# A change to a kernel

A Trainium2 kernel in Tile. Each change is traced through the code before it is run; then its result is given, and at the end why.

## The inputs

From the reference program:

~~~python
D_MODEL = 1024
BATCH = 1
SEQ = 512
DEPTH = 1
GDN_HEADS = 8
GDN_DK = 128
GDN_DV = 128
GDN_CONV = 4
GDN_CHUNK = 64
DIL_PATTERN = ((128, 1), (512, 4), (2048, 16))
DIL_HEADS_PER_GROUP = 4
DIL_HD = 128
DIL_BLOCK = 128
N_EXPERTS = 64
TOP_K = 8
N_GROUPS = 8
TOPK_GROUPS = 4
D_EXPERT = 256
D_SHARED = 256
ROUTE_SCALE = 2.5
MOE_TOKEN_BLOCK = 512
EPS = 1e-6
GDN_QK_W = GDN_HEADS * GDN_DK
GDN_V_W = GDN_HEADS * GDN_DV
N_DIL_GROUPS = len(DIL_PATTERN)
DIL_HEADS = N_DIL_GROUPS * DIL_HEADS_PER_GROUP
DIL_W = DIL_HEADS * DIL_HD
DIL_OUT_W = DIL_HEADS_PER_GROUP * DIL_HD
SPLIT_WIDTHS = (GDN_QK_W, GDN_QK_W, GDN_V_W, GDN_V_W, GDN_HEADS, GDN_HEADS,
                DIL_W, DIL_W, DIL_W, D_MODEL, D_MODEL)
IN_W = sum(SPLIT_WIDTHS)
SPLIT_OFFSETS = tuple(sum(SPLIT_WIDTHS[:i + 1]) for i in range(len(SPLIT_WIDTHS) - 1))
kernel_name = "hybrid_gdn_dilated_moe_adaln"
_drawn_inputs = setup_inputs
def setup_inputs(seed: int = 0) -> dict:
    key = jax.random.key(seed)
    ks = jax.random.split(key, 24)
    L, D, E = DEPTH, D_MODEL, N_EXPERTS
    nrm = lambda k, shape, scale: jax.random.normal(k, shape, jnp.float32) * scale
    dt = jnp.exp(jax.random.uniform(ks[7], (L, GDN_HEADS), jnp.float32, math.log(1e-3), math.log(1e-1)))
    return {
        "x": nrm(ks[0], (BATCH, SEQ, D), 1.0),
        "c": nrm(ks[1], (BATCH, D), 1.0),
        "w_ada": nrm(ks[2], (L, D, 6 * D), 0.5 * D ** -0.5),
        "b_ada": nrm(ks[3], (L, 6 * D), 0.02),
        "g_mix": 1.0 + nrm(ks[4], (L, D), 0.05),
        "w_in": nrm(ks[5], (L, D, IN_W), D ** -0.5),
        "gdn_conv_w": nrm(ks[6], (L, GDN_CONV, 2 * GDN_QK_W + GDN_V_W), 0.5),
        "gdn_a_log": jnp.log(jax.random.uniform(ks[8], (L, GDN_HEADS), jnp.float32, 1.0, 16.0)),
        "gdn_dt_bias": dt + jnp.log(-jnp.expm1(-dt)),
        "gdn_norm_g": 1.0 + nrm(ks[9], (L, GDN_DV), 0.05),
        "dil_q_norm_g": 1.0 + nrm(ks[10], (L, DIL_HD), 0.05),
        "dil_k_norm_g": 1.0 + nrm(ks[11], (L, DIL_HD), 0.05),
        "w_up_gdn": nrm(ks[12], (L, GDN_V_W, D), GDN_V_W ** -0.5),
        "w_up_dil": nrm(ks[13], (L, DIL_OUT_W, D), DIL_OUT_W ** -0.5),
        "w_out": nrm(ks[14], (L, D, D), D ** -0.5),
        "g_ffn": 1.0 + nrm(ks[15], (L, D), 0.05),
        "w_router": nrm(ks[16], (L, D, E), D ** -0.5),
        "router_bias": nrm(ks[17], (L, E), 0.01),
        "w_exp_gate": nrm(ks[18], (L, E, D, D_EXPERT), D ** -0.5),
        "w_exp_up": nrm(ks[19], (L, E, D, D_EXPERT), D ** -0.5),
        "w_exp_down": nrm(ks[20], (L, E, D_EXPERT, D), D_EXPERT ** -0.5),
        "w_sh_gate": nrm(ks[21], (L, D, D_SHARED), D ** -0.5),
        "w_sh_up": nrm(ks[22], (L, D, D_SHARED), D ** -0.5),
        "w_sh_down": nrm(ks[23], (L, D_SHARED, D), D_SHARED ** -0.5),
    }
def setup_inputs(seed=0):
    import zlib
    import numpy as np
    out = dict(_drawn_inputs(seed))
    spreads = {}
    factors = {'gdn_norm_g': 3.615, 'dil_q_norm_g': 8.0, 'dil_k_norm_g': 7.662}
    for name, (base, spread) in spreads.items():
        noise = np.random.default_rng([zlib.crc32(name.encode()), seed]).standard_normal(out[name].shape)
        drawn = base * np.exp(spread * noise) if base else spread * noise
        out[name] = __import__('jax').numpy.asarray(drawn.astype(out[name].dtype))
    for name, factor in factors.items():
        out[name] = (out[name] * factor).astype(out[name].dtype)
    return out
~~~

## The kernel

This version passes the check below. Parts that the changes do not touch are left out, as marked.

~~~python
from contextlib import ExitStack
import concourse.bass as bass
import concourse.tile as tile
from concourse import mybir
# ... lines 5 to 12 stand in the diff
AF = mybir.ActivationFunctionType
ALU = mybir.AluOpType
AX = mybir.AxisListType
PSUM = bass.MemoryType.PSUM
DRAM = bass.MemoryType.DRAM
P = 128
T = 512
D = 1024
KD = D // P
NT = T // P
EPS = 1e-6
H = 8
# ... lines 25 to 35 stand in the diff
class Fixed:
    def __init__(self, tiles):
        self.tiles = tiles
        self.turn = {tag: 0 for tag in tiles}
    def tile(self, shape, dt, name=None, tag=None, bufs=None):
        ts = self.tiles[tag]
        self.turn[tag] += 1
        return ts[(self.turn[tag] - 1) % len(ts)]
def take(pool, specs):
    tiles = {}
    for tag, (shape, dt, bufs) in specs.items():
        tiles[tag] = []
        for _ in range(bufs):
            t = pool.tile(shape, dt, name="fx", tag=tag, bufs=bufs)
            tiles[tag].append(t)
    return Fixed(tiles)
class Builder:
    def __init__(self, ctx, tc, A, out, dbg=None, stop=None):
# ... lines 54 to 56 left out
        self.ring = ctx.enter_context(tc.tile_pool(name="ring", bufs=2))
        self.dram = ctx.enter_context(tc.tile_pool(name="scratch", bufs=1, space=DRAM))
# ... lines 59 to 62 left out
    def ps_tp(self):
        t = self.psum.tile([P, 512], F32, name="ps_tp", tag="tp", bufs=2)
        return t
# ... lines 66 to 74 left out
    def split8(self, src, kd, n, pool_half=False):
# ... lines 76 to 79 left out
        for j in range(2):
# ... lines 81 to 84 left out
            eng = nc.gpsimd if pool_half and j else nc.vector
# ... lines 86 to 107 left out
    def constants(self):
# ... lines 109 to 111 left out
        self.pw = c.tile([P, 2], F32, name="pw")
# ... lines 113 to 122 left out
        th = c.tile([P, KD], F32, name="cth")
        nc.scalar.activation(th, cc, AF.Tanh, scale=0.5)
        nc.vector.scalar_tensor_tensor(th, th, 1.0, cc, op0=ALU.add, op1=ALU.mult)
# ... lines 126 to 137 left out
        ps = self.ps_tp()
# ... lines 139 to 157 left out
    def ada_block(self, c0):
        nc = self.nc
        w = self.ada_load(c0)
        acc = self.ring.tile([P, 256], F32, name="acc", tag="acc", bufs=2)
# ... lines 162 to 165 left out
    def ada_columns(self, pool, idx, ps):
        nc = self.nc
        for b in range(4):
# ... lines 169 to 179 left out
            acc = self.ada_block(idx * D + b * 256)
# ... lines 181 to 183 left out
    def ada_rows(self, b):
        nc = self.nc
        idx, bb = 2 + b // 4, b % 4
        acc = self.ada_block(idx * D + bb * 256)
# ... lines 188 to 198 left out
    def input_stage(self, pool):
# ... lines 200 to 219 left out
        def adar():
            if turn[0] % 4 == 1:
                two.append(pool.tile([P, 2048], F32, name="adar", tag="ekq", bufs=2))
            return two[-1][:, 0:1024] if turn[0] % 4 == 1 else two[-1][:, 1024:2048]
        two = []
# ... lines 225 to 239 left out
        for k in range(KD):
            xk = xnT[k // 4][:, k % 4, :]
            eng = nc.gpsimd if k % 3 == 2 else nc.vector
# ... lines 243 to 254 left out
        ps = self.ps_mm()
# ... lines 256 to 315 left out
    def conv_silu(self, pool, ps, col, out):
# ... lines 317 to 322 left out
        th = pool.tile([P, T], F32, name="cth2", tag="cth2", bufs=1)
        nc.scalar.activation(th, y, AF.Tanh)
        nc.vector.scalar_tensor_tensor(out, th, 1.0, y, op0=ALU.add, op1=ALU.mult)
# ... lines 326 to 405 left out
        ps = self.ps_tp()
# ... lines 407 to 412 left out
    def gdn_solve(self, pool):
# ... lines 414 to 427 left out
        self.tb = self.dram.tile([P, 32, 32], F32, name="tb")
# ... lines 429 to 468 left out
    def gdn_recur(self, pool, pair):
# ... lines 470 to 473 left out
        for c in range(NT):
            cs = slice(c * P, (c + 1) * P)
            for hh in range(HALF):
                h = hd0 + hh
                u = hh * NT + c
                if c:
# ... lines 480 to 485 left out
                    qs = pool.tile([P, P], F32, name="qs", tag="qs", bufs=2)
# ... lines 487 to 512 left out
        for hh in range(HALF):
            k2 = pool.tile([P, NT], F32, name="k2", tag="k2", bufs=2)
            m = pool.tile([P, NT], F32, name="mo", tag="mo", bufs=2)
# ... lines 516 to 523 left out
            ov = self.vn[:, hh * NT : (hh + 1) * NT, :]
            nc.vector.tensor_tensor(ov, ov, m[:, :, None].to_broadcast([P, NT, P]), op=ALU.mult)
    def gdn(self, dq0):
        nc, tc = self.nc, self.tc
        with tc.tile_pool(name="gdn", bufs=1, side="right", reuse_waits="tile") as pool:
# ... lines 529 to 543 left out
    def gdn_z(self, pool, dq0, pair):
# ... lines 545 to 558 left out
        for hh in range(HALF):
            ov = self.vn[:, hh * NT : (hh + 1) * NT, :]
# ... lines 561 to 564 left out
    def dil_project(self, pq, g, pr):
        nc = self.nc
        res, later = [], []
# ... lines 568 to 578 left out
        def turn(kind, dst, i2, qn):
# ... lines 580 to 582 left out
            ov = dst.rearrange("p h (i t) -> p i h t", t=P)[:, i2 * 2 : i2 * 2 + 2]
# ... lines 584 to 611 left out
    def dil_attend(self, pool, g, pr, qT, kT, vv):
# ... lines 613 to 616 left out
        for i2 in range(2 if g else NT):
            sc = pool.tile([P, 512], F32, name="sc", tag="sc", bufs=2)
            ps = self.ps_sm()
            if g:
                xs = slice(i2 * 4, i2 * 4 + 4)
                s3 = sc.rearrange("p (x t) -> p x t", t=P)
# ... lines 623 to 629 left out
            else:
                xs = slice(i2 * 2, i2 * 2 + 2)
                lo = P if i2 == 0 else 0
                s3 = sc.rearrange("p (x t) -> p x t", t=256)[:, :, lo:256]
# ... lines 634 to 677 left out
        nc.gpsimd.iota(r4, pattern=[[0, 4], [1, 32]], base=0, channel_multiplier=0)
        nc.gpsimd.iota(rp, pattern=[[0, 4], [0, 32]], base=0, channel_multiplier=1)
# ... lines 680 to 721 left out
    def dil_mix(self, pool, pr):
# ... lines 723 to 726 left out
        for hf in range(2):
            xs = slice(4 * hf, 4 * hf + 4)
            eng = nc.vector if hf else nc.gpsimd
# ... lines 730 to 733 left out
        w0, = self.dil_weights(pool, "n", [st[0], so[1], so[2]], (0,))
# ... lines 735 to 764 left out
    def dilated(self, ypool, dq0):
# ... lines 766 to 768 left out
        first = self.dil_project(dq0, 0, 0)
        with tc.tile_pool(name="dil", bufs=1, side="right", reuse_waits="tile") as pool:
# ... lines 771 to 826 left out
    def meta_constants(self, late):
# ... lines 828 to 831 left out
        self.wr = [late.tile([P, KD, E], F32R, name="wr%d" % s, tag="wr%d" % s, bufs=1) for s in range(2)]
        nc.scalar.copy(self.wr[0], wr)
        nc.vector.tensor_sub(self.wr[1], wr, self.wr[0].bitcast(F32))
        self.rb = c.tile([P, E], F32, name="rb")
# ... lines 836 to 841 left out
        onesb = c.tile([P, P], BF16, name="onesb")
        nc.vector.memset(onesb, 1.0)
        self.onesb = onesb
        self.strict = c.tile([P, P], BF16, name="strict")
        nc.vector.tensor_tensor(self.strict, self.incl, self.ident, op=ALU.subtract)
        io = c.tile([P, P], I32, name="io")
        nc.gpsimd.iota(io, pattern=[[1, P]], base=0, channel_multiplier=0)
        self.iota = c.tile([P, P], F32, name="iota")
        nc.vector.tensor_copy(self.iota, io)
        self.iota1 = c.tile([P, P], BF16, name="iota1")
        nc.vector.tensor_scalar_add(self.iota1, self.iota, 1.0)
        self.rows = c.tile([P, NT], I32, name="rows")
        nc.gpsimd.iota(self.rows, pattern=[[P, NT]], base=0, channel_multiplier=1)
        self.ipf = c.tile([P, 1], F32, name="ipf")
        nc.vector.tensor_copy(self.ipf, self.rows[:, 0:1])
        self.pad = c.tile([P, 1], F32, name="pad")
# ... lines 858 to 872 stand in the diff
        self.pre2 = c.tile([P, NT + 1, 2, NPAIR], BF16, name="pre2")
# ... lines 874 to 896 stand in the diff
    def route(self, a, b):
        nc, n = self.nc, b - a
        th = self.thr[:, a:b]
        sel4 = self.ring.tile([P, NT, E], F32, name="r_sel", tag="row", bufs=2)
        g8 = self.ring.tile([P, NT, 8, 8], F32, name="r_g8", tag="row", bufs=2)
        sel = sel4[:, 0:n]
        nc.vector.scalar_tensor_tensor(sel, th, 0.5, self.rb[:, None, :].to_broadcast([P, n, E]), op0=ALU.mult,
# ... lines 904 to 917 left out
        nb = ng.rearrange("p i g -> p (i g)")[:, :, None].to_broadcast([P, n * 8, 8])
# ... lines 919 to 924 left out
        mask = self.maskb[:, a:b]
        nc.vector.tensor_tensor(mask, rep[:, 0:n], sel, op=ALU.not_equal)
        for i in range(a, b):
            nc.vector.tensor_tensor(self.pre[:, i + 1, :], self.pre[:, i, :], self.maskb[:, i, :], op=ALU.add)
        nc.vector.tensor_scalar(th, th, 1.0, 1e-30, op0=ALU.add, op1=ALU.max)
        for i in range(n):
            nc.vector.scalar_tensor_tensor(self.comb[:, a + i], th[:, i], 1.0, mask[:, i], op0=ALU.mult, op1=ALU.mult,
# ... lines 932 to 934 left out
        nc.vector.tensor_tensor(self.comb[:, a:b], self.comb[:, a:b], sm[:, :, 0:1].to_broadcast([P, n, E]),
                                op=ALU.mult)
    def split3(self, dst, src, r):
        nc = self.nc
        nc.vector.tensor_copy(dst[0], src)
        nc.vector.tensor_tensor(r, src, dst[0], op=ALU.subtract)
        nc.vector.tensor_copy(dst[1], r)
        nc.vector.tensor_tensor(r, r, dst[1], op=ALU.subtract)
# ... lines 943 to 955 stand in the diff
        pc = self.ps_tp()
        nc.tensor.matmul(pc[0:E, 0:1], self.pre[:, NT, :], self.onesb[:, 0:1], start=True, stop=True)
        nc.tensor.matmul(pc[0:E, 1 : 1 + E], self.onesb[:, 0:E], self.pre[:, NT, :], start=True, stop=True)
        kc, kr = self.keyc, self.keyr
        nc.vector.scalar_tensor_tensor(kc, pc[0:E, 0:1], 64.0, kc, op0=ALU.mult, op1=ALU.add)
# ... lines 961 to 972 stand in the diff
        pt = self.ps_tp()
        for i in range(NT):
            self.transpose(pt[0:E, i * P : (i + 1) * P], self.comb[:, i, :])
        nc.scalar.copy(ct, pt[0:E].rearrange("e (i t) -> e i t", t=P))
# ... lines 977 to 983 stand in the diff
        nc.vector.tensor_single_scalar(mk, w4, 0.0, op=ALU.not_equal)
        nc.vector.tensor_tensor(mk[:, :, 0], mk[:, :, 0], mk[:, :, 1], op=ALU.is_gt)
    def pair_rows(self):
        nc, c, mk = self.nc, self.meta, self.mk
        n2 = 2 * NPAIR
        pre = self.pre2
        for i in range(NT):
            nc.vector.tensor_tensor(pre[:, i + 1], pre[:, i], mk[:, i], op=ALU.add)
        po = self.ps_tp()
        o = po[:, 0 : NT * n2]
        o4 = o.rearrange("p (i s q) -> p i s q", i=NT, s=2)
        flat = lambda x: x.rearrange("p i s q -> p (i s q)")
        nc.tensor.matmul(o, self.strict, flat(mk), start=True, stop=False)
        nc.tensor.matmul(o, self.onesb, flat(pre[:, 0:NT]), start=False, stop=True)
        cnt = po[:, NT * n2 : NT * n2 + n2]
        nc.tensor.matmul(cnt, self.onesb, pre[:, NT].rearrange("p s q -> p (s q)"), start=True, stop=True)
        u = self.sp3
        nc.vector.scalar_tensor_tensor(u, o4, 1.0, mk, op0=ALU.add, op1=ALU.mult)
        pos = self.posm[:, :, 0:NPAIR]
        cb = cnt[:, NPAIR:n2]
        nc.vector.tensor_tensor(pos, mk[:, :, 0], cb[:, None, :].to_broadcast([P, NT, NPAIR]), op=ALU.mult)
        nc.vector.tensor_tensor(pos, pos, u[:, :, 0], op=ALU.add)
        nc.vector.tensor_tensor(pos, pos, u[:, :, 1], op=ALU.add)
# ... lines 1007 to 1016 stand in the diff
            s = slice(j * 1024, j * 1024 + 1024)
            raw = self.raw4()
            nc.sync.dma_start(raw, src[:, s])
            nc.scalar.copy(hi[:, s], raw)
            nc.vector.tensor_sub(lo[:, s], raw, hi[:, s].bitcast(F32))
        return hi, lo
    def output_stage(self, late, ypool, dq0):
# ... lines 1024 to 1043 left out
        for b in range(2):
            cs = slice(b * 256, b * 256 + 256)
            for j in range(2):
                ks = slice(4 * j, 4 * j + 4)
# ... lines 1048 to 1084 left out
        def turn(i):
# ... lines 1086 to 1089 left out
            else:
                xh, xl = [[late.tile([P, 4, P], F32R, name="xs", tag="gt%d" % s, bufs=2) for _ in range(2)]
                          for s in range(2)]
            for kk in range(2):
                pt = self.ps_mm() if i % 2 else self.ps_tp()
# ... lines 1095 to 1098 left out
                nc.scalar.copy(xh[kk], p3)
                nc.vector.tensor_sub(xl[kk], p3, xh[kk].bitcast(F32))
            xs[i] = lambda s, k: (xh, xl)[s][k // 4][:, k % 4, :]
        def router(i):
            lg = self.ps_sm()
            self.mm3(lg[:, 0:E], xs[i], lambda s, k: self.wr[s][:, k, :], KD)
            self.hold = nc.scalar.activation(self.thr[:, i], lg[:, 0:E], AF.Tanh, scale=0.5).ins
        ths = {}
        def shared_up(i):
            au = self.ps_sm()
            for a in range(2):
                self.mm3(au[:, a * 256 : a * 256 + 256], xs[i],
                         lambda s, k: sgu[a][s][:, k * 256 : k * 256 + 256], KD)
            ths[i] = self.gated(((self.meta, "sh_t", 2),), au, 1.0)
        def shared_down(i):
            hh = self.turned((None, (late, "sh_h", 1), (late, "sh_l", 1)), ths[i])
            y = dq0.tile([P, D], F32, name="ysh", tag="dv", bufs=1) if i % 2 else wt.rearrange("p n t -> p (n t)")
            for n in range(2):
                ps = self.ps_mm()
                self.mm3(ps, lambda s, k: hh[s][:, k, :],
                         lambda s, k: sd[s][:, k * D + n * 512 : k * D + n * 512 + 512], 2)
                cs = slice(n * 512, n * 512 + 512)
                nc.vector.tensor_mul(y[:, cs], ps, self.gt2[:, cs])
            self.scatter(self.rows[:, i : i + 1], y)
# ... lines 1123 to 1126 left out
        ring8 = lambda: [self.ring.tile([P, 2048], F32R, name=tag, tag=tag, bufs=2) for tag in ("hi8", "lo8")]
# ... lines 1128 to 1140 left out
        shared_up(0)
        turn(2)
        router(1)
        turn(3)
        router(2)
        router(3)
        self.route(0, NT)
        shared_up(1)
        shared_down(0)
        self.positions()
# ... lines 1151 to 1157 stand in the diff
            self.pair_weights()
            shared_up(3)
            self.pair_rows()
        def rest():
            xl = late.tile([P, 4, 4, P], F32R, name="xl", tag="mT00", bufs=1)
            self.fx.tiles["xl"] = [xl[:, x] for x in range(4)]
            rx = late.tile([P, 2, 1024], F32, name="rx", tag="mT01", bufs=1)
# ... lines 1165 to 1173 stand in the diff
        nc = self.nc
        p, tag, bufs = pools[0]
        th = p.tile([P, 256], F32, name="sw_t", tag=tag, bufs=bufs)
        self.gate_ins = [nc.scalar.activation(th, au[:, 0:256], AF.Silu).ins,
                         nc.vector.scalar_tensor_tensor(th, th, comb, au[:, 256:512], op0=ALU.mult, op1=ALU.mult).ins]
        return th
    def turned(self, pools, th):
        nc = self.nc
        ps = self.ps_sm()
        for j in range(2):
            self.transpose(ps[:, j * P : (j + 1) * P], th[:, j:256:2])
# ... lines 1185 to 1189 left out
        self.turn_ins = [nc.scalar.copy(hi, p3).ins, nc.vector.tensor_sub(lo, p3, hi.bitcast(F32)).ins]
        return hi, lo
    def slot(self, ps, col, eng, iota):
        nc = self.nc
        oh = self.ring.tile([P, NT, P], BF16, name="oh", tag="row", bufs=2)
        for i in range(NT):
            eng.tensor_scalar(oh[:, i, :], iota, col(i)[0], None, op0=ALU.is_equal)
        def sums():
            for i in range(NT):
# ... lines 1199 to 1238 stand in the diff
        nc.vector.tensor_tensor(m[:, :, 0], m[:, :, 0], m[:, :, 1], op=ALU.add)
        nc.vector.scalar_tensor_tensor(m[:, :, 0], m[:, :, 2], self.npad, m[:, :, 0], op0=ALU.mult, op1=ALU.add)
        nc.vector.tensor_scalar(idx, m[:, :, 0], self.pad, None, op0=ALU.add)
        w = m[:, :, 3:9].rearrange("p k (s x) -> p k s x", x=3)
        nc.vector.tensor_tensor(cmb, w[:, :, :, 0], w[:, :, :, 1], op=ALU.add)
        nc.vector.tensor_tensor(cmb, cmb, w[:, :, :, 2], op=ALU.add)
    def expert_tiles(self, late, dq0):
# ... lines 1246 to 1251 left out
        sw = [late.tile([P, 2, 2, P], F32R, name="sw%d" % x, tag="wr%d" % x, bufs=1) for x in range(2)]
        self.fx = Fixed({"xh": [late.tile([P, 4, P], F32R, name="xh", tag="gt%d" % (x // 2), bufs=2) for x in range(4)],
                         "xl": [], "sw_h": [sw[0][:, x] for x in range(2)], "sw_l": [sw[1][:, x] for x in range(2)]})
        self.fx.turn["xl"] = 0
        self.xg = []
        for tag in ("dq", "dk"):
            x = dq0.tile([P, D], F32, name="xg", tag=tag, bufs=1)
            nc.gpsimd.memset(x, 0.0)
            self.xg.append(x)
# ... lines 1261 to 1278 left out
    def gate_up_weights(self, w, load):
        nc = self.nc
        g = self.weight_set(w, 0)
        for j in range(2):
            for a in range(2):
                raw = self.raw_tile()
                load(raw, a, j)
                def split(a=a, j=j, raw=raw):
                    rv = raw.rearrange("p (k f) -> p k f", f=256)
# ... lines 1288 to 1293 left out
                    eng = nc.gpsimd if (self.low_pool.pop(0) if self.low_pool else a == 1 and j == 0) else nc.vector
# ... lines 1295 to 1331 left out
    def gate_up(self, x, w, mid):
        nc = self.nc
        g = self.weight_set(w, 0)
        au = self.ps_sm()
        o = au.rearrange("p (a f) -> p a f", a=2)
# ... lines 1337 to 1344 left out
        return au
    def down(self, ps, hh, w, first, last):
        nc = self.nc
        d = self.weight_set(w, 1)
        for n in range(2):
            for k in range(2):
                c = k * D + n * 512
                r = [d[s][:, c : c + 512] for s in range(2)]
                nc.tensor.matmul(ps[n], hh[0][:, k, :], r[0], start=first and k == 0, stop=False)
                nc.tensor.matmul(ps[n], hh[0][:, k, :], r[1], start=False, stop=False)
# ... lines 1355 to 1362 stand in the diff
            if n < len(tiles):
                slots[n] = prepare(n)
                rows[n] = self.gather(n, slots[n][0])
        def weights(kind, w):
# ... lines 1367 to 1373 stand in the diff
            self.down(out[n], hh, w, a == 0, last)
            if last:
                y = self.ytile()
                for h in range(2):
                    cs = slice(h * 512, h * 512 + 512)
                    nc.vector.tensor_mul(y[:, cs], out[n][h], self.gt2[:, cs])
                del out[n]
                self.scatter(slots[n][0], y)
        self.load_ins = None
        self.pending = []
        weights(self.gate_up_weights, 0)
        if between[0]:
            between[0]()
        begin(0)
        begin(1)
        if between[1]:
            between[1]()
        x[0] = self.tile_rows(rows.pop(0))
        weights(self.gate_up_weights, 1)
# ... lines 1393 to 1399 stand in the diff
                x[n + 1] = self.tile_rows(rows.pop(n + 1))
            hh = []
            def mid():
                if e:
                    hh.append(self.turned(sw, th))
                for split in self.pending:
# ... lines 1406 to 1412 stand in the diff
                weights(self.gate_up_weights, w + 2)
            if e == 0:
                weights(self.down_weights, 1)
                if between[2]:
                    between[2]()
# ... lines 1418 to 1420 left out
            if e == 1 and between[3]:
                between[3]()
        finish(len(flat) - 1, self.turned(sw, th))
    def ytile(self):
        self.yturn = getattr(self, "yturn", 0) + 1
        if len(self.ys) < 2:
# ... lines 1427 to 1430 left out
            self.ys.append(y)
        return self.ys[self.yturn % 2 - 1]
    def experts(self, between):
        nc = self.nc
        self.xreg = {}
        later = []
# ... lines 1437 to 1444 stand in the diff
        def load(w, raw, a, j):
            if w < NS:
                with self.behind():
                    self.load_ins = nc.sync.dma_start(raw, self.wexp[a][w][:, j * 1024 : j * 1024 + 1024]).ins
# ... lines 1449 to 1455 stand in the diff
        if (a, j) == (0, 0):
            with self.behind():
                self.xreg[w % 2] = nc.values_load(number, engines=(mybir.EngineType.SP,), min_val=0, max_val=E - 1)
# ... lines 1459 to 1461 left out
    def behind(self):
        return self.tc.issue_after(self.load_ins) if self.load_ins else ExitStack()
    def extra_table(self):
# ... lines 1465 to 1483 stand in the diff
        nc.vector.tensor_scalar(t[:, 0:1], ps[0:NQ, 0:1], 2 * P + 0.5, None, op0=ALU.is_gt)
# ... lines 1485 to 1491 stand in the diff
        cum = c.tile([NQ, 1], F32, name="o_cum")
        nc.vector.tensor_copy(cum, pc[0:NQ, 0:1])
        tot = c.tile([P, 1], I32, name="o_tot")
        nc.vector.tensor_copy(tot, pc[:, 1:2])
        un = c.tile([P, NJ], F32, name="o_un")
        nc.vector.tensor_copy(un, self.iota[:, 0:NJ])
        self.blocks = []
        for b in (4, 3, 2, 1, 0):
            w0 = 32 - (2 << b)
            self.blocks.append((b, w0))
            hb = c.tile([P, 1], I32, name="o_hb", tag="o_hb", bufs=2)
# ... lines 1503 to 1505 left out
            ws = slice(w0, w0 + (1 << b))
            nc.vector.tensor_scalar(un[:, ws], un[:, ws], hf, -float(w0), op0=ALU.add, op1=ALU.add)
        r = c.tile([NQ, 2 * NJ], F32, name="o_r")
        nc.vector.tensor_scalar(r[:, 0:NJ], un[0:NQ, :], cum, None, op0=ALU.is_ge)
        nc.vector.tensor_scalar_mul(r[:, NJ : 2 * NJ], r[:, 0:NJ], ext)
        pu = self.ps_tp()
        nc.tensor.matmul(pu[:, 0 : 2 * NJ], self.ones[0:NQ, :], r, start=True, stop=True)
        eu = self.eu = c.tile([P, NJ], F32, name="o_eu")
        nc.vector.tensor_copy(eu, pu[:, 0:NJ])
# ... lines 1515 to 1523 stand in the diff
        for s in range(2):
            nc.tensor.matmul(pj[0:1, s * NJ : (s + 1) * NJ], ids[:, s : s + 1], oh, start=True, stop=True)
        self.wj = c.tile([1, 2 * NJ], I32, name="o_wj")
        nc.vector.tensor_copy(self.wj, pj[0:1, 0 : 2 * NJ])
        self.bits = c.tile([1, 6], I32, name="o_bits")
# ... lines 1529 to 1531 left out
    def extra_slot(self, u):
        nc, c = self.nc, self.meta
        oh = self.ring.tile([P, 256], F32, name="o_oh", tag="acc", bufs=2)[:, 0:NQ]
        nc.vector.tensor_scalar(oh, self.iota[:, 0:NQ], self.eu[:, u : u + 1], None, op0=ALU.is_equal)
# ... lines 1536 to 1542 stand in the diff
        rw = c.tile([P, NT, 9], F32, name="o_rw", tag="o_rw", bufs=2)
        for i in range(NT):
            s2 = sel[:, 256 : 256 + 9 * NQ].rearrange("p (x q) -> p x q", q=NQ)
            nc.vector.tensor_tensor(s2, self.rv[:, i].rearrange("p q x -> p x q"),
                                    oh[:, None, :].to_broadcast([P, 9, NQ]), op=ALU.mult)
            nc.vector.tensor_reduce(rw[:, i], s2, axis=AX.X, op=ALU.add)
        nc.vector.tensor_copy(rv, rw)
        idx = c.tile([P, 1], I32, name="o_idx", tag="o_idx", bufs=4)
        cmb = c.tile([P, 1, 2], F32, name="o_cmb", tag="o_cmb", bufs=4)
        m = self.slm[:, u % 3, 3:4]
        ps = self.ps_tp()[:, 0:9]
        self.slot(lambda: ps, lambda i: (pos[:, i : i + 1], rv[:, i, :]), nc.gpsimd, self.iota1)()
        nc.scalar.copy(m[:, 0, :], ps)
        self.slot_out(m, idx, cmb)
        return idx, cmb[:, 0]
    def overflow(self):
        nc, tc = self.nc, self.tc
        ps = [P, 512]
        self.ring = take(self.ring, {"row": ([P, NT, P], BF16, 2),
                                     "acc": ([P, 256], F32, 2)})
        self.psum = take(self.psum, {"mm": (ps, F32, 3), "tp": (ps, F32, 2), "sm": (ps, F32, 3)})
        self.meta = take(self.meta, {"o_pos": ([P, NT], F32, 2), "o_rv": ([P, NT, 9], BF16, 2),
                                     "o_rw": ([P, NT, 9], F32, 2), "o_idx": ([P, 1], I32, 4),
                                     "o_cmb": ([P, 1, 2], F32, 4)})
# ... lines 1567 to 1573 stand in the diff
            for b, w0 in self.blocks:
                block(b, w0)
@with_exitstack
def hybrid_kernel(ctx, tc, A, out, dbg=None, stop=None):
    b = Builder(ctx, tc, A, out, dbg, stop)
    nc = tc.nc
    dq0 = ctx.enter_context(tc.tile_pool(name="dq0", bufs=1))
    b.modd = b.dram.tile([4, D], F32, name="modd")
    b.h2d = b.dram.tile([T, D], F32, name="h2d")
    b.acc = out[0]
# ... lines 1584 to 1589 left out
    b.meta = ctx.enter_context(tc.tile_pool(name="meta", bufs=1, reuse_waits="tile"))
    late = ctx.enter_context(tc.tile_pool(name="late", bufs=1, side="right", reuse_waits="tile"))
# ... lines 1592 to 1612 left out
~~~

## The check

Each version is built for the chip and then run in the instruction-level simulator with its race detector on. The run must end, and the outputs must be finite and agree with the reference within bounds. A version can fail by a data race, a semaphore race, a deadlock, NaN or inf, wrong values, a read of memory that it has not written, or a refusal by the build. The simulator fills memory that was never written with NaN and refuses most reads of bytes that still belong to an earlier tile. Tile gives a tile its slot at its first write; tiles of one tag take their slots in the order in which the code first writes them, while other ready work may be reordered; a deadlock over slots is found when the kernel is built.

## Change 1, to the kernel above

~~~diff
--- before.py
+++ after.py
@@ -5,8 +5,6 @@
 from concourse._compat import with_exitstack
 from concourse.masks import make_identity
 F32 = mybir.dt.float32
-FL = 2
-LATE_W, LATE_J = 12,1
 F32R = mybir.dt.float32r
 BF16 = mybir.dt.bfloat16
 I32 = mybir.dt.int32
@@ -25,11 +23,12 @@
 DK = 128
 HALF = 2
 E = 64
-NS = 4
+NS = 2
 NPAIR = (E - NS) // 2
-NQ = NPAIR + NS
-DOUBLE = 6
+NO = 3
+NQ = NPAIR + NS + NO
 NJ = 31
+TRIPLES = (3, 11, 19)
 BIG = 1e30
 C_K, C_Q, C_V, C_Z, C_BA = 1024, 0, 2048, 3072, 4096
 C_DQ, C_DK, C_DV, C_GA, C_GB = 4112, 5648, 7184, 8720, 9744
@@ -858,15 +857,13 @@
         nc.vector.tensor_scalar_add(self.pad, self.ipf, float(T))
         self.npad = c.tile([P, 1], F32, name="npad")
         nc.vector.tensor_scalar_mul(self.npad, self.pad, -1.0)
-        self.iota2 = c.tile([P, P], BF16, name="iota2")
-        nc.vector.tensor_scalar_add(self.iota2, self.iota1, float(P))
         self.rv = self.opool.tile([P, NT, NQ, 9], BF16, name="rv", tag="o4", bufs=4)
         for i in range(NT):
             nc.gpsimd.memset(self.rv[:, i, :, 0:1], float(P * i))
         nc.vector.tensor_copy(self.rv[:, :, :, 1].rearrange("p i q -> p (i q)"),
                               self.ipf.to_broadcast([P, NT * NQ]))
         nc.gpsimd.memset(self.rv[:, :, :, 2:3], 1.0)
-        nc.gpsimd.memset(self.rv[:, :, NPAIR:NQ, 6:9], 0.0)
+        nc.gpsimd.memset(self.rv[:, :, NPAIR : NPAIR + NS, 6:9], 0.0)
         self.maskb = c.tile([P, NT, E], BF16, name="maskb")
         self.pre = c.tile([P, NT + 1, E], BF16, name="pre")
         nc.gpsimd.memset(self.pre[:, 0, :], 0.0)
@@ -874,23 +871,25 @@
         nc.gpsimd.memset(self.pre2[:, 0], 0.0)
         tb = self.opool.tile([P, 1024], F32, name="tb", tag="o4", bufs=4)
         self.comb = tb[:, 0:256].rearrange("p (i e) -> p i e", e=E)
-        self.posm, self.posx = [tb[:, 256 + x : 256 + x + NT * NQ].rearrange("p (i q) -> p i q", q=NQ)
-                                for x in (0, NT * NQ)]
-        self.sp3 = tb[:, 528 : 528 + NT * 2 * NPAIR].rearrange("p (i s q) -> p i s q", i=NT, s=2)
-        self.wab = tb[:, 768 : 768 + NT * 2 * NPAIR].rearrange("p (i s q) -> p i s q", i=NT, s=2)
-        self.thr = tb[:, 528 : 528 + NT * E].rearrange("p (i e) -> p i e", e=E)
-        self.ranks = c.tile([E, 2 * NPAIR], F32, name="ranks")
-        nc.vector.tensor_copy(self.ranks[:, 0:NPAIR], self.iota[0:E, 0:NPAIR])
-        nc.vector.tensor_scalar(self.ranks[:, NPAIR : 2 * NPAIR], self.iota[0:E, NPAIR : 2 * NPAIR], -1.0,
-                                float(3 * NPAIR - 1), op0=ALU.mult, op1=ALU.add)
+        self.posm = tb[:, 256 : 256 + NT * NQ].rearrange("p (i q) -> p i q", q=NQ)
+        self.sp3 = tb[:, 400 : 400 + NT * 2 * NPAIR].rearrange("p (i s q) -> p i s q", i=NT, s=2)
+        self.wab = tb[:, 656 : 656 + NT * 2 * NPAIR].rearrange("p (i s q) -> p i s q", i=NT, s=2)
+        self.thr = tb[:, 400 : 400 + NT * E].rearrange("p (i e) -> p i e", e=E)
+        self.ranks = c.tile([E, 2, NQ], F32, name="ranks")
+        nc.vector.memset(self.ranks, -1.0)
+        nc.vector.tensor_copy(self.ranks[:, 0, 0:NPAIR], self.iota[0:E, 0:NPAIR])
+        nc.vector.tensor_scalar(self.ranks[:, 1, 0:NPAIR], self.iota[0:E, 0:NPAIR], -1.0, float(2 * NPAIR - 1),
+                                op0=ALU.mult, op1=ALU.add)
+        nc.vector.tensor_copy(self.ranks[:, :, NPAIR + NS : NQ],
+                              self.iota[0:E, 0 : 2 * NO].rearrange("e (s q) -> e s q", s=2))
         self.keyr = c.tile([E, E], F32, name="keyr")
         self.keyc = c.tile([E, 1], F32, name="keyc")
         for k, v in ((self.keyr, self.iota[0:E, 0:E]), (self.keyc, self.ipf[0:E])):
             nc.vector.tensor_scalar(k, v, NS - 0.5, -1e6, op0=ALU.is_lt, op1=ALU.mult)
             nc.vector.tensor_tensor(k, k, v, op=ALU.subtract)
         self.slm = c.tile([P, 3, 4, 9], F32, name="slm")
-        self.idx = c.tile([P, NQ + DOUBLE], I32, name="idx")
-        self.cmb = c.tile([P, NQ + DOUBLE, 2], F32, name="cmb")
+        self.idx = c.tile([P, NQ], I32, name="idx")
+        self.cmb = c.tile([P, NQ, 2], F32, name="cmb")
         self.wexp = [A["w_exp_gate"][0].rearrange("e (p k) f -> e p (k f)", k=KD),
                      A["w_exp_up"][0].rearrange("e (p k) f -> e p (k f)", k=KD),
                      A["w_exp_down"][0].rearrange("e (p j) d -> e p (j d)", j=2)]
@@ -943,13 +942,14 @@
         nc.vector.tensor_copy(dst[2], r)
     def positions(self):
         nc = self.nc
-        self.split3([self.rv[:, :, NPAIR:NQ, 3 + x] for x in range(3)], self.comb[:, :, 0:NS],
+        qs = slice(NPAIR, NPAIR + NS)
+        self.split3([self.rv[:, :, qs, 3 + x] for x in range(3)], self.comb[:, :, 0:NS],
                     self.sp3[:, :, 0, 0:NS])
         ps = self.ps_tp()
         o = ps[:, 0 : NT * NS].rearrange("p (i q) -> p i q", q=NS)
         nc.tensor.matmul(o, self.strict, self.maskb[:, :, 0:NS], start=True, stop=False)
         nc.tensor.matmul(o, self.onesb, self.pre[:, 0:NT, 0:NS], start=False, stop=True)
-        nc.vector.scalar_tensor_tensor(self.posm[:, :, NPAIR:NQ], o, 1.0, self.maskb[:, :, 0:NS], op0=ALU.add,
+        nc.vector.scalar_tensor_tensor(self.posm[:, :, qs], o, 1.0, self.maskb[:, :, 0:NS], op0=ALU.add,
                                        op1=ALU.mult)
     def pair_experts(self):
         nc, c = self.nc, self.meta
@@ -961,12 +961,13 @@
         nc.vector.scalar_tensor_tensor(kr, pc[0:E, 1 : 1 + E], 64.0, kr, op0=ALU.mult, op1=ALU.add)
         rank = c.tile([E, 1], F32, name="rank")
         nc.vector.scalar_tensor_tensor(kr, kr, kc, self.ones[0:E, 0:E], op0=ALU.is_gt, op1=ALU.mult, accum_out=rank)
-        self.perm = c.tile([E, 2 * NPAIR], F32, name="perm")
+        self.perm = c.tile([E, 2, NQ], F32, name="perm")
         nc.vector.tensor_scalar(self.perm, self.ranks, rank, None, op0=ALU.is_equal)
         pi = self.ps_tp()
-        nc.tensor.matmul(pi[0:1, 0 : 2 * NPAIR], self.ipf[0:E], self.perm, start=True, stop=True)
-        self.wi = c.tile([1, 2 * NPAIR], I32, name="wi")
-        nc.vector.tensor_copy(self.wi, pi[0:1, 0 : 2 * NPAIR])
+        nc.tensor.matmul(pi[0:1, 0 : 2 * NQ], self.ipf[0:E], self.perm.rearrange("e s q -> e (s q)"),
+                         start=True, stop=True)
+        self.wi = c.tile([1, 2 * NQ], I32, name="wi")
+        nc.vector.tensor_copy(self.wi, pi[0:1, 0 : 2 * NQ])
     def pair_weights(self):
         nc, c = self.nc, self.meta
         ct = self.dq0.tile([P, T], F32, name="ct", tag="qn", bufs=1)[0:E].rearrange("e (i t) -> e i t", t=P)
@@ -977,7 +978,7 @@
         n2 = 2 * NPAIR
         pw = self.ps_tp()
         for i in range(NT):
-            nc.tensor.matmul(pw[:, i * n2 : (i + 1) * n2], ct[:, i, :], self.perm, start=True, stop=True)
+            nc.tensor.matmul(pw[:, i * n2 : (i + 1) * n2], ct[:, i, :], self.perm[:, :, 0:NPAIR], start=True, stop=True)
         w4 = pw[:, 0 : NT * n2].rearrange("p (i s q) -> p i s q", i=NT, s=2)
         nc.scalar.copy(self.wab, w4)
         mk = self.mk = c.tile([P, NT, 2, NPAIR], BF16, name="mk")
@@ -1007,10 +1008,25 @@
         rw = self.rv[:, :, 0:NPAIR, 3:9].rearrange("p i q (s x) -> p i s q x", x=3)
         for s in range(2):
             self.split3([rw[:, :, s, :, x] for x in range(3)], self.wab[:, :, s], u[:, :, s])
-        self.two = c.tile([P, DOUBLE], F32, name="two")
-        nc.vector.tensor_copy(self.two, cnt[:, 0:DOUBLE])
-        nc.vector.tensor_tensor(self.two, self.two, cb[:, 0:DOUBLE], op=ALU.add)
-        nc.vector.tensor_scalar(self.two, self.two, P + 0.5, -float(P), op0=ALU.is_gt, op1=ALU.mult)
+    def over_rows(self):
+        nc, c = self.nc, self.meta
+        qs = slice(NPAIR + NS, NQ)
+        ov = c.tile([P, NT, 2, NO], BF16, name="ov")
+        nc.vector.tensor_single_scalar(ov, self.posm[:, :, 0 : 2 * NO].rearrange("p i (s q) -> p i s q", s=2), P + 0.5,
+                                       op=ALU.is_gt)
+        mo = self.mo = c.tile([P, NT, NO], BF16, name="mo")
+        nc.vector.tensor_tensor(mo, ov[:, :, 0], ov[:, :, 1], op=ALU.max)
+        for s in range(2):
+            nc.vector.tensor_tensor(self.rv[:, :, qs, 3 + 3 * s : 6 + 3 * s], self.rv[:, :, s * NO : s * NO + NO, 3:6],
+                                    ov[:, :, s, :, None].to_broadcast([P, NT, NO, 3]), op=ALU.mult)
+        ps = self.ps_tp()
+        flat = lambda x: x.rearrange("p i q -> p (i q)")
+        nc.tensor.matmul(ps[:, 0 : NT * NO], self.strict, flat(mo), start=True, stop=False)
+        for i in range(1, NT):
+            nc.tensor.matmul(ps[:, i * NO : NT * NO], self.onesb, flat(mo[:, 0 : NT - i]), start=False,
+                             stop=(i == NT - 1))
+        o = ps[:, 0 : NT * NO].rearrange("p (i q) -> p i q", q=NO)
+        nc.vector.scalar_tensor_tensor(self.posm[:, :, qs], o, 1.0, mo, op0=ALU.add, op1=ALU.mult)
     def split_flat(self, src, hi, lo):
         nc = self.nc
         for j in range(2):
@@ -1151,7 +1167,7 @@
         self.make_jobs()
         self.expert_tiles(late, dq0)
         def slots():
-            self.four_slots(0)
+            self.group_slots(0)
             shared_up(2)
             self.pair_experts()
             shared_down(1)
@@ -1165,9 +1181,9 @@
             self.raws[8:10] = [rx[:, x] for x in range(2)]
         def pairs():
             shared_down(2)
-            self.four_slots(4)
+            self.group_slots(NS)
             shared_down(3)
-        self.experts((slots, rest, pairs, None))
+        self.experts((slots, rest, pairs, self.over_rows))
     def swiglu(self, pools, au, comb):
         return self.turned(pools, self.gated(pools, au, comb))
     def gated(self, pools, au, comb):
@@ -1199,40 +1215,48 @@
                 nc.tensor.matmul(ps(), oh[:, i, :], col(i)[1], start=(i == 0), stop=(i == NT - 1))
         return sums
     def make_jobs(self):
-        self.jobs = [(NPAIR + e, False, [e]) for e in range(NS)]
+        self.jobs = [(NPAIR + e, [(e, 0)]) for e in range(NS)]
         self.pairs = []
-        two, one = list(range(DOUBLE)), list(range(DOUBLE, NPAIR))
-        for j in range(NPAIR):
-            u = (two if (j % 5 == 1 and two) else one).pop(0)
-            w = NS + 2 * j
-            if u < DOUBLE:
-                self.jobs.append((u, True, [w]))
-            self.jobs.append((u, False, [w, w + 1]))
-            self.pairs += [u, NPAIR + u]
+        def weights(s, u):
+            self.pairs.append(s * NQ + u)
+            return NS + len(self.pairs) - 1
+        q = 0
+        for u in range(2 * NO, NPAIR):
+            if u - 2 * NO in TRIPLES:
+                v = q + NO
+                b, a, c, d = weights(1, q), weights(0, q), weights(0, v), weights(1, v)
+                self.jobs += [(q, [(b, 1), (a, 0)]), (NPAIR + NS + q, [(a, 0), (c, 1)]), (v, [(c, 0), (d, 1)])]
+                q += 1
+            self.jobs.append((u, [(weights(0, u), 0), (weights(1, u), 1)]))
+    def group(self, k):
+        if k < NS:
+            return 0, 0, NS
+        g = (k - NS) // 4
+        return g + 1, NS + 4 * g, min(NS + 4 * g + 4, len(self.jobs))
     def tile_slot(self, k, eng, ps=None):
         nc = self.nc
-        q, second, _ = self.jobs[k]
-        m = self.slm[:, (k // 4) % 3]
+        q = self.jobs[k][0]
+        g, first, end = self.group(k)
+        m = self.slm[:, g % 3, 0 : end - first]
+        x = k - first
         bank = []
         def place():
             if not bank:
-                bank.append(ps[:, k % 4 * 9 : k % 4 * 9 + 9] if ps is not None else self.ps_tp()[:, 0:9])
+                bank.append(ps[:, x * 9 : x * 9 + 9] if ps is not None else self.ps_tp()[:, 0:9])
             return bank[0]
-        sums = self.slot(place, lambda i: (self.posm[:, i, q : q + 1], self.rv[:, i, q, :]), eng,
-                         self.iota2 if second else self.iota1)
+        sums = self.slot(place, lambda i: (self.posm[:, i, q : q + 1], self.rv[:, i, q, :]), eng, self.iota1)
         def rest():
             sums()
             if ps is None:
-                nc.scalar.copy(m[:, k % 4, :], bank[0])
-            elif k % 4 == 3:
-                nc.scalar.copy(m.rearrange("p k x -> p (k x)"), ps[:, 0:36])
-            if k % 4 == 3:
-                ks = slice(k - 3, k + 1)
-                self.slot_out(m, self.idx[:, ks], self.cmb[:, ks])
+                nc.scalar.copy(m[:, x, :], bank[0])
+            elif k + 1 == end:
+                nc.scalar.copy(m.rearrange("p k x -> p (k x)"), ps[:, 0 : 9 * (end - first)])
+            if k + 1 == end:
+                self.slot_out(m, self.idx[:, first:end], self.cmb[:, first:end])
         return rest
-    def four_slots(self, k):
+    def group_slots(self, k):
         ps = self.ps_tp()
-        for x in range(k, k + 4):
+        for x in range(k, self.group(k)[2]):
             self.tile_slot(x, self.nc.vector, ps)()
     def slot_out(self, m, idx, cmb):
         nc = self.nc
@@ -1355,8 +1379,8 @@
                 nc.tensor.matmul(ps[n], hh[1][:, k, :], r[0], start=False, stop=last and k == 1)
     def run(self, tiles, prepare, load, between=(None,) * 4):
         nc = self.nc
-        flat = [(n, a, w) for n, ws in enumerate(tiles) for a, w in enumerate(ws)]
-        final = {w: e for e, (n, a, w) in enumerate(flat)}
+        flat = [(n, a, w, s) for n, ws in enumerate(tiles) for a, (w, s) in enumerate(ws)]
+        final = {w: e for e, (n, a, w, s) in enumerate(flat)}
         slots, rows, x, out = {}, {}, {}, {}
         sw = ((self.ring, "acc", 2), (self.fx, "sw_h", 2), (self.fx, "sw_l", 2))
         def begin(n):
@@ -1367,7 +1391,7 @@
             if w in final:
                 kind(w, lambda raw, a, j: load(w, raw, a, j))
         def finish(e, hh):
-            n, a, w = flat[e]
+            n, a, w, _ = flat[e]
             if a == 0:
                 out[n] = [self.ps_mm(), self.ps_mm()]
             last = a == len(tiles[n]) - 1
@@ -1393,7 +1417,7 @@
         self.hold = None
         weights(self.down_weights, 0)
         th = None
-        for e, (n, a, w) in enumerate(flat):
+        for e, (n, a, w, s) in enumerate(flat):
             if a == 0 and e:
                 begin(n + 2)
             if a == len(tiles[n]) - 1 and n + 1 < len(tiles):
@@ -1406,7 +1430,7 @@
                     split()
                 self.pending = []
             au = self.gate_up(x[n], w, mid)
-            th = self.gated(sw, au, slots[n][1][:, a : a + 1])
+            th = self.gated(sw, au, slots[n][1][:, s : s + 1])
             if e >= 2 and final[flat[e - 2][2]] == e - 2:
                 weights(self.down_weights, flat[e - 2][2] + 2)
             if final[w] == e:
@@ -1437,8 +1461,8 @@
         def prepare(n):
             if later:
                 later.pop()()
-            if n >= 3 and n + 5 < len(self.jobs):
-                later.append(self.tile_slot(n + 5, nc.gpsimd))
+            if n >= 2 and n + 4 < len(self.jobs):
+                later.append(self.tile_slot(n + 4, nc.gpsimd))
             if n == 16:
                 self.extra_table()
             return self.idx[:, n : n + 1], self.cmb[:, n]
@@ -1449,7 +1473,7 @@
             else:
                 u = self.pairs[w - NS]
                 self.dyn_load(w, self.wi[:, u : u + 1], raw, a, j)
-        self.run([ws for _, _, ws in self.jobs], prepare, load, between)
+        self.run([ws for _, ws in self.jobs], prepare, load, between)
         self.overflow()
     def dyn_load(self, w, number, raw, a, j):
         nc = self.nc
@@ -1465,19 +1489,22 @@
         nc, c = self.nc, self.meta
         cu = c.tile([P, NQ], BF16, name="o_cu")
         nc.vector.tensor_tensor(cu[:, 0:NPAIR], self.pre2[:, NT, 0], self.pre2[:, NT, 1], op=ALU.add)
-        nc.vector.tensor_copy(cu[:, NPAIR:NQ], self.pre[:, NT, 0:NS])
+        nc.vector.tensor_copy(cu[:, NPAIR : NPAIR + NS], self.pre[:, NT, 0:NS])
+        co = cu[:, NPAIR + NS : NQ]
+        nc.vector.tensor_tensor(co, self.mo[:, 0], self.mo[:, 1], op=ALU.add)
+        for i in range(2, NT):
+            nc.vector.tensor_tensor(co, co, self.mo[:, i], op=ALU.add)
         ps = self.ps_tp()
         nc.tensor.matmul(ps[0:NQ, 0:1], cu, self.onesb[:, 0:1], start=True, stop=True)
         for s in range(2):
-            nc.tensor.matmul(ps[0:NPAIR, 1 + s : 2 + s], self.perm[:, s * NPAIR : (s + 1) * NPAIR], self.ipf[0:E],
+            nc.tensor.matmul(ps[0:NQ, 1 + s : 2 + s], self.perm[:, s], self.ipf[0:E],
                              start=True, stop=True)
         ids = c.tile([NQ, 2], F32, name="o_ids")
         nc.vector.tensor_scalar(ids[:, 0:1], self.ipf[0:NQ], -float(NPAIR), 0.0, op0=ALU.add, op1=ALU.max)
+        nc.vector.scalar_tensor_tensor(ids[:, 0:1], self.ipf[0:NQ], NPAIR + NS - 0.5, ids[:, 0:1], op0=ALU.is_lt,
+                                       op1=ALU.mult)
         nc.vector.memset(ids[:, 1:2], 0.0)
-        nc.vector.tensor_copy(ids[0:NPAIR], ps[0:NPAIR, 1:3])
-        two = c.tile([NQ, 1], F32, name="o_two")
-        nc.vector.memset(two, 0.0)
-        nc.vector.tensor_scalar(two[0:DOUBLE], ps[0:DOUBLE, 0:1], P + 0.5, None, op0=ALU.is_gt)
+        nc.vector.tensor_add(ids, ids, ps[0:NQ, 1:3])
         ext = c.tile([NQ, 1], F32, name="o_ext")
         t = c.tile([NQ, 2], F32, name="o_t")
         nc.vector.tensor_scalar(ext, ps[0:NQ, 0:1], P + 0.5, None, op0=ALU.is_gt)
@@ -1485,7 +1512,7 @@
         nc.vector.tensor_scalar(t[:, 1:2], ps[0:NQ, 0:1], 3 * P + 0.5, None, op0=ALU.is_gt)
         nc.vector.tensor_add(ext, ext, t[:, 0:1])
         nc.vector.tensor_add(ext, ext, t[:, 1:2])
-        nc.vector.tensor_tensor(ext, ext, two, op=ALU.subtract)
+        nc.vector.scalar_tensor_tensor(ext, self.ipf[0:NQ], 2 * NO - 0.5, ext, op0=ALU.is_gt, op1=ALU.mult)
         pc = self.ps_tp()
         nc.tensor.matmul(pc[0:NQ, 0:1], self.incl[0:NQ, 0:NQ], ext, start=True, stop=True)
         nc.tensor.matmul(pc[:, 1:2], self.ones[0:NQ, :], ext, start=True, stop=True)
@@ -1515,9 +1542,6 @@
         bu = self.bu = c.tile([P, NJ], F32, name="o_bu")
         nc.vector.tensor_tensor(bu, un, pu[:, NJ : 2 * NJ], op=ALU.subtract)
         nc.vector.tensor_scalar(bu, bu, 1.0, float(P), op0=ALU.add, op1=ALU.mult)
-        nc.vector.tensor_copy(self.posx, self.posm)
-        px = self.posx[:, :, 0:DOUBLE]
-        nc.vector.tensor_tensor(px, px, self.two[:, None, :].to_broadcast([P, NT, DOUBLE]), op=ALU.add)
         oh = c.tile([NQ, NJ], F32, name="o_ohj")
         nc.vector.tensor_scalar(oh, eu[0:NQ], self.ipf[0:NQ], None, op0=ALU.is_equal)
         pj = self.ps_tp()
@@ -1536,7 +1560,7 @@
         pos = c.tile([P, NT], F32, name="o_pos", tag="o_pos", bufs=2)
         sel = self.raw_tile()
         s3 = sel[:, 0 : NT * NQ].rearrange("p (i q) -> p i q", q=NQ)
-        nc.vector.tensor_tensor(s3, self.posx, oh[:, None, :].to_broadcast([P, NT, NQ]), op=ALU.mult)
+        nc.vector.tensor_tensor(s3, self.posm, oh[:, None, :].to_broadcast([P, NT, NQ]), op=ALU.mult)
         nc.vector.tensor_reduce(pos, s3, axis=AX.X, op=ALU.add)
         nc.vector.tensor_scalar(pos, pos, self.bu[:, u : u + 1], None, op0=ALU.subtract)
         rv = c.tile([P, NT, 9], BF16, name="o_rv", tag="o_rv", bufs=2)
@@ -1567,7 +1591,7 @@
         def block(b, w0):
             n = nc.values_load(self.bits[:, b : b + 1], min_val=0, max_val=16)
             with tc.If(n > 0):
-                self.run([[2 * x, 2 * x + 1] for x in range(1 << b)], lambda x: self.extra_slot(w0 + x),
+                self.run([[(2 * x, 0), (2 * x + 1, 1)] for x in range(1 << b)], lambda x: self.extra_slot(w0 + x),
                          lambda w, raw, a, j: self.dyn_load(w, self.wj[:, w % 2 * NJ + w0 + w // 2 :][:, 0:1], raw, a, j))
         n = nc.values_load(self.bits[:, 5:6], min_val=0, max_val=NJ)
         with tc.If(n > 0):
~~~

### Trace

1. Hunks in diff order.
 - Constants: NS 4→2, NPAIR 30→31, NO=3, NQ 34→36, TRIPLES added; FL, LATE_W, LATE_J and DOUBLE go.
 - meta_constants: iota2 removed; `rv` becomes [P,4,36,9] BF16 on tag "o4"; `tb` columns re-cut, posx dropped; `ranks` is [64,2,36]; `idx`/`cmb` are 36 wide.
 - positions: slice NPAIR:NPAIR+NS.
 - pair_experts, pair_weights: `perm` [64,2,36], `wi` [1,72].
 - pair_rows: `two` removed. New `over_rows` makes columns 33..35 of `posm` and `rv`, with one "tp" bank.
 - output_stage: group_slots(0), group_slots(NS), and over_rows as between[3].
 - make_jobs, group, tile_slot: new job list and variable group size.
 - run: jobs carry (w, s). prepare looks ahead from n>=2 by 4.
 - extra_table, extra_slot, overflow: over columns enter the counts; posx gives way to posm.

2. Space in `tb` (1024 columns). comb 0..255; posm 256..399 (4*36=144); sp3 400..647 (4*2*31=248); wab 656..903; thr 400..655. sp3 overlays only thr, as before, and wab starts where thr ends. `rv` takes 4*36*9*2 = 2592 bytes, below the 4096 that `tb` sets for the "o4" slot. This closes.

3. Ranks and perm. Columns 0..30 of s=0 hold 0..30; s=1 holds 61..31; together ranks 0..61 for 62 paired experts. Columns 31,32 stay -1 and match nothing. Columns 33..35 hold 0,1,2 and 3,4,5. The first NS experts get key -1e6, hence ranks 62 and 63. `wi` holds 72 entries and `self.pairs` stores s*36+u, the same order as "e s q -> e (s q)". Consistent.

4. pair_weights. Is `self.perm[:, :, 0:NPAIR]` legal as moving operand? It has 2*31 = 62 columns, step 1 with a gap, and the output has 62 columns; four of them take 248 of 512 fp32 in one bank. The element counts agree. Whether the builder objects to a 3-D operand against a 2-D output is not settled by a printed line.

5. over_rows arithmetic. `ov` is [P,4,2,3] from posm columns 0..5. For s=0, rv columns 33..35, entries 3:6, get pair 0..2's first weight; for s=1, entries 6:9 get pair 3..5's. The broadcast operand is [P,4,3,3], three free dims. Prefix sums: strict over 12 columns with start, then i=1 adds mo blocks 0..2 to columns 3..11, i=2 blocks 0..1 to 6..11, i=3 block 0 to 9..11. Block j receives all blocks before it. The first matmul covers all 12 columns, so the later ones accumulate where bits are set, as the Trainium skill's PSUM page describes. Values are right, provided the function runs before its readers.

6. Job list by hand. `q=0`. NS jobs are indices 0 and 1 (columns 31, 32). u runs from 6: u=6 gives 0, not in TRIPLES, index 2; u=7 index 3; u=8 index 4; u=9 gives 3, in TRIPLES: index 5 is pair 0, index 6 is `NPAIR + NS + q` = column 33, index 7 is pair 3, index 8 is u=9. In the end 2+25+9 = 36 jobs. Groups: 0..1, 2..5, 6..9, and finally 34..35. The copies are 9*2=18 columns for group 0 and 36 for group 1. Job 6 is thus the first reader of column 33.

7. When is column 33 read, relative to over_rows? In `run`: between[0] does group_slots(0); begin(0) and begin(1) call prepare(0), prepare(1), which queue nothing since n>=2 fails. At e=0, `between[2]()` runs group_slots(2), jobs 2..5: columns 6, 7, 8, 0, all written by pair_rows in slots(). That part is sound.
 Now tile 2. At e=1 (n=1, a=0, a single-expert job) the code does `begin(n + 2)` = begin(3), then, since a is the last of one, `x[n + 1] = self.tile_rows(rows.pop(n + 1))`, which pops rows[2]. rows[2] is set only inside begin(2). No printed line calls begin(2); lines 1418 to 1420 are left out, but the pop at e=1 forces the call to have come during e=0 or earlier.
 begin(2) calls prepare(2): n>=2 and 2+4 < 36, so `self.tile_slot(6, nc.gpsimd)` runs.

8. What tile_slot(6) does. q = 33. `self.slot(...)` issues at once, for i=0..3, `eng.tensor_scalar(oh[:, i, :], iota, col(i)[0], None, op0=ALU.is_equal)` with col(i)[0] = `self.posm[:, i, 33:34]`. The matmuls are deferred into `rest`. The deferred half is popped at prepare(3), i.e. begin(3) at the top of e=1, and reads `self.rv[:, i, 33, :]`, entries 0..8.

9. When does over_rows run? `if e == 1 and between[3]: between[3]()` stands near the end of the e=1 body, after begin(3). So the trace order is: GpSimd read of posm column 33 (before e=1), matmul read of rv column 33 (top of e=1), tile_slot(7) for pair 3, and only then over_rows, which writes both. Dependencies follow the traced order, so the later write waits for the earlier reads; no schedule reverses them.

10. Could something else have filled those bytes? posm columns: positions writes 31..32, pair_rows writes 0..30. No printed line writes 33..35 before over_rows. The offsets are tb columns 256+36i+33 = 289, 325, 361, 397, outside comb (0..255) and thr/sp3 (from 400). rv entries 0..2 of column 33 are set, but the memset of 6:9 covers only `NPAIR : NPAIR + NS`, and 3:6 is nobody's; entries 3..8 are unwritten too. The reads hit bytes the tile never received: either NaN fill, or bytes of an earlier tile at that address, which the simulator refuses.

11. Was the old look-ahead shaped otherwise? It queued n+5 from n=3, where every job's column was already written by positions or pair_rows. The new order needs column 33 one loop trip earlier than it is made.

12. Remaining places. tile_slot's other groups: slm[:, g%3, 0:end-first] is in range (at most 4). extra_table: ids for 31, 32 are 0, 1 through max and the is_lt factor; over columns get expert ids from perm; ext is zeroed for columns 0..5. cu for 33..35 sums mo over four tiles at n=16, after over_rows. `bits` and overflow keep their shapes. No second fault appears.

13. Weighing. The early read of posm column 33 is certain on every schedule, and comes before the matmul's read of the unwritten rv entries. The first event is a read of bytes no one has written in this tile. A refusal of the read is the likely report. Forecast: failure by an unwritten read.

Verdict before the run: it reads memory that it has not written, or goes out of bounds (chance of passing: 4 in 100).

### Result

The version read memory that it had not written, or went out of bounds.

~~~text
RuntimeError: Attempt to read data for sbuf tensor tb_7963 (id: 1069) accessed memory that's potentially conflicting with
  - ybh_6940 (line 738, id: 962)
~~~

## Trying a fix

Steps 7 to 10 found this fault. The message's tb_7963 (id 1069) holds `posm`, whose column 33 is unwritten when `tile_slot(6)` reads it; ybh_6940 (line 738, id 962) is the earlier tile still recorded there. `over_rows` must run before tile 2 begins, inside `pairs()`.

~~~diff
--- before.py
+++ after.py
@@ -1183,6 +1183,7 @@
             shared_down(2)
             self.group_slots(NS)
+            self.over_rows()
             shared_down(3)
-        self.experts((slots, rest, pairs, self.over_rows))
+        self.experts((slots, rest, pairs, None))
     def swiglu(self, pools, au, comb):
         return self.turned(pools, self.gated(pools, au, comb))
~~~

`pair_rows` has already filled columns 0 to 5, and `group_slots(NS)` must precede tile 2, so its neighbour `over_rows` likely precedes `tile_slot(6)` too. Both `posm` and `rv` column 33 then exist. No tile is added; one "tp" bank is merely taken earlier. The remaining risk is what the failure hid: the partial-width accumulation in `over_rows`, the shared experts in the new job list, and the overflow counts. The traced arithmetic of all three looks sound. Chance of passing: 80 in 100.

The patched version passed the check.

The run confirms the new place for `over_rows` and shows no hidden second fault; the patched version was not run on a chip. The patch cures the fault: `posm` and `rv` column 33 are both made before tile 2's look-ahead, so no other place needs mending. It gives up the call at e = 1, where this work could follow the first tile. The hook `if e == 1 and between[3]` now has no user.

## Why change 1 failed

Dependencies follow the traced order, so a producer called after its reader supplies nothing. Before the change the look-ahead asked only for columns that `positions` or `pair_rows` had filled. The rule that bytes of an earlier tile may not be read is the checker's. A chip would be harmed (not run): by the code, job 6 is placed from stale positions, and its matmuls use unwritten `rv` entries.

The trace in hindsight. The forecast was right. Steps 6 to 9 decided it. Step 7 inferred `begin(2)` from the later pop because its lines are left out; the pass after moving `over_rows` alone agrees with it. The message settles step 10's alternative: the bytes held an earlier tile, and the read was refused. The patched version settles step 4's operand doubt, since it keeps `self.perm[:, :, 0:NPAIR]`, and it bears out step 12, which found no second fault. The unwritten `rv` read of step 10 has the same cause and is gone there too.

To carry over. When a change adds jobs whose columns are produced by a callback inside the loop, work out the job's index, the trip at which the look-ahead first reads its column, and the trip at which the callback writes it.
